# A change to a kernel

A Trainium2 kernel in Tile. Each change is traced through the code before it is run; then its result is given, and at the end why.

## The inputs

From the reference program:

~~~python
D_MODEL = 1024
BATCH = 1
SEQ = 1024
DEPTH = 1
N_ATT_HEADS = 4
ATT_DK = 64
ATT_DV = 2 * ATT_DK
ATT_QK_W = N_ATT_HEADS * 2 * ATT_DK
ATT_V_W = N_ATT_HEADS * ATT_DV
Q_BLOCK = 128
CHUNK = 128
SGU_GROUPS = 4
SGU_GROUP_DIM = 128
SGU_W = SGU_GROUPS * SGU_GROUP_DIM
IN_W = 2 * ATT_QK_W + ATT_V_W + 2 * SGU_W
BRANCH_W = ATT_V_W + SGU_W
N_EXPERTS = 16
CAP_FACTOR = 2
D_FF_EXPERT = 2048
EPS = 1e-6
kernel_name = "hybrid_diffattn_sgu_ec_moe_encoder"
_drawn_inputs = setup_inputs
def setup_inputs(seed: int = 0) -> dict:
    key = jax.random.key(seed)
    ks = jax.random.split(key, 24)
    f32 = jnp.float32
    L, D = DEPTH, D_MODEL
    nrm = lambda k, shape, scale: jax.random.normal(k, shape, f32) * scale
    return {
        "x": jax.random.normal(ks[0], (BATCH, SEQ, D), f32),
        "norm_mix_g": 1.0 + nrm(ks[1], (L, D), 0.02),
        "w_in": nrm(ks[2], (L, D, IN_W), D ** -0.5),
        "w_gate": nrm(ks[3], (L, D, 2 * D), D ** -0.5),
        "b_gate": nrm(ks[4], (L, 2 * D), 0.02),
        "lam_q1": nrm(ks[5], (L, ATT_DK), 0.1),
        "lam_k1": nrm(ks[6], (L, ATT_DK), 0.1),
        "lam_q2": nrm(ks[7], (L, ATT_DK), 0.1),
        "lam_k2": nrm(ks[8], (L, ATT_DK), 0.1),
        "subln_g": 1.0 + nrm(ks[9], (L, ATT_DV), 0.02),
        "sgu_ln_g": 1.0 + nrm(ks[10], (L, SGU_W), 0.02),
        "sgu_ln_b": nrm(ks[11], (L, SGU_W), 0.02),
        "sgu_w": nrm(ks[12], (L, SGU_GROUPS, CHUNK, CHUNK), CHUNK ** -0.5),
        "sgu_b": 1.0 + nrm(ks[13], (L, SGU_GROUPS, CHUNK), 0.02),
        "w_branch": nrm(ks[14], (L, BRANCH_W, D), (BRANCH_W // 2) ** -0.5),
        "w_out": nrm(ks[15], (L, D, D), D ** -0.5),
        "norm_ffn_g": 1.0 + nrm(ks[16], (L, D), 0.02),
        "w_router": nrm(ks[17], (L, D, N_EXPERTS), D ** -0.5),
        "w_e_gate": nrm(ks[18], (L, N_EXPERTS, D, D_FF_EXPERT), D ** -0.5),
        "w_e_up": nrm(ks[19], (L, N_EXPERTS, D, D_FF_EXPERT), D ** -0.5),
        "w_e_down": nrm(ks[20], (L, N_EXPERTS, D_FF_EXPERT, D), D_FF_EXPERT ** -0.5),
        "final_norm_g": 1.0 + nrm(ks[21], (D,), 0.02),
    }
def setup_inputs(seed=0):
    import zlib
    import numpy as np
    out = dict(_drawn_inputs(seed))
    spreads = {}
    factors = {'b_gate': 8.0,
     'lam_q1': 8.0,
     'lam_k2': 3.091,
     'subln_g': 5.011,
     'sgu_ln_g': 6.726,
     'sgu_ln_b': 7.367,
     'sgu_b': 7.644,
     'norm_ffn_g': 4.49,
     'final_norm_g': 2.749}
    for name, (base, spread) in spreads.items():
        noise = np.random.default_rng([zlib.crc32(name.encode()), seed]).standard_normal(out[name].shape)
        drawn = base * np.exp(spread * noise) if base else spread * noise
        out[name] = __import__('jax').numpy.asarray(drawn.astype(out[name].dtype))
    for name, factor in factors.items():
        out[name] = (out[name] * factor).astype(out[name].dtype)
    return out
~~~

## The kernel

This version passes the check below. Lines that stand in the diff are not repeated here, as marked.

~~~python
import math
from contextlib import ExitStack
import concourse.bass as bass
import concourse.tile as tile
from concourse import mybir
from concourse._compat import with_exitstack
F32 = mybir.dt.float32
F32R = mybir.dt.float32r
BF = mybir.dt.bfloat16
I32 = mybir.dt.int32
AF = mybir.ActivationFunctionType
OP = mybir.AluOpType
AX = mybir.AxisListType
S, D = 1024, 1024
H = 4
# ... lines 16 to 22 stand in the diff
    return ap.bitcast(F32)
@with_exitstack
def block_kernel(ctx, tc, x, wpre, wexp, cols, rows, sguw, out):
    nc = tc.nc
    ctx.enter_context(tc.manual_schedule())
# ... lines 28 to 37 stand in the diff
        return psp.tile(list(shape), F32, name=name, tag="t", bufs=2)
    mm = nc.tensor.matmul
    raw, hi, lo = {}, {}, {}
# ... lines 41 to 47 stand in the diff
    def split(i):
        h = slot([128, 1024], F32R, "whi")
        l = slot([128, 1024], F32R, "wlo")
        r = raw.pop(i)
        nc.scalar.activation(h, r, AF.Copy)
        nc.vector.tensor_sub(l, r, f32(h))
        hi[i], lo[i] = h, l
    def advance(i, sa, ra):
        while state["load"] <= min(i + ra, NPIECE - 1):
            load(state["load"])
            state["load"] += 1
        while state["split"] <= min(i + sa, NPIECE - 1):
            split(state["split"])
            state["split"] += 1
    def take(i):
        return hi.pop(i), lo.pop(i)
    colt = cst.tile([128, 33 + 128], F32, name="colt")
    nc.gpsimd.dma_start(colt, cols)
    g_mix, b_gate, g_sub, g_ffn = colt[:, 0:8], colt[:, 8:24], colt[:, 24:25], colt[:, 25:33]
    w_r = colt[:, 33:161].rearrange("p (k e) -> p k e", k=8)
    ramp = cst.tile([128, 128], F32, name="ramp")
    nc.gpsimd.iota(ramp, pattern=[[1, 128]], base=0, channel_multiplier=-1,
                   allow_small_or_imprecise_dtypes=True)
    ident = cst.tile([128, 128], F32, name="ident")
    nc.vector.tensor_scalar(ident, ramp, 0.0, None, op0=OP.is_equal)
    tri = cst.tile([128, 128], BF, name="tri")
    nc.vector.tensor_scalar(tri, ramp, 0.0, None, op0=OP.is_ge)
    ones_b = cst.tile([128, 128], BF, name="ones_b")
    nc.vector.memset(ones_b, 1.0)
    ones_f = cst.tile([128, 128], F32, name="ones_f")
    nc.vector.memset(ones_f, 1.0)
    slots_f = cst.tile([128, 128], F32, name="slots_f")
    nc.gpsimd.iota(slots_f, pattern=[[1, 128]], base=1, channel_multiplier=0,
                   allow_small_or_imprecise_dtypes=True)
    stat = cst.tile([128, 8, 8], F32, name="stat")
    acc_d = drm.tile([S, D], F32, name="acc_d")
    h2_d = drm.tile([S, D], F32, name="h2_d")
    gate_d = drm.tile([16, 128, 1024], F32, name="gate_d")
    stk_d = drm.tile([10, 128, 1024], F32R, name="stk_d")
    def bcast_row(t, lo_, n):
        nc.gpsimd.dma_start(t, bass.AP(tensor=rows.tensor, offset=rows.offset + lo_, ap=[[0, 128], [1, n]]))
    def rstd_of(dst, ssq, n, eng=None):
        nc.vector.tensor_scalar(dst, ssq, 1.0 / n, EPS, op0=OP.mult, op1=OP.add)
        nc.vector.reciprocal(dst, dst)
        nc.scalar.activation(dst, dst, AF.Sqrt)
    xt = []
    for t in range(8):
        v = slot([128, 1024], F32, "x")
        nc.sync.dma_start(v, x[t * 128:(t + 1) * 128, :])
# ... lines 97 to 116 stand in the diff
                nc.tensor.transpose(p[:, j * 128:(j + 1) * 128], xt[4 * n + j][:, k * 128:(k + 1) * 128], ident)
            h_, l_ = hT[k][0][:, n * 512:(n + 1) * 512], hT[k][1][:, n * 512:(n + 1) * 512]
            nc.scalar.activation(h_, p, AF.Copy, scale=g_mix[:, k:k + 1])
            nc.vector.scalar_tensor_tensor(l_, p, g_mix[:, k:k + 1], f32(h_), op0=OP.mult, op1=OP.subtract)
    def gemm_t(p, w, rh, halves=(0, 1), cut=lambda w, k: w[:, k * 128:(k + 1) * 128], nk=8):
        wh, wl = w
        for ns in (halves if isinstance(halves[0], tuple) else (halves,)):
            for k in range(nk):
                rhh, rhl = rh[k]
                for a, b, first, last in ((wh, rhh, k == 0, False), (wh, rhl, False, False),
                                          (wl, rhh, False, k == nk - 1)):
                    for n in ns:
                        mm(p[:, n * 512:(n + 1) * 512], cut(a, k), b[:, n * 512:(n + 1) * 512],
                           start=first, stop=last)
    def gemm_n(p, lhs, ws):
        for k in range(8):
            lh, ll = lhs(k)
            wh, wl = ws[k // 2]
            wh, wl = wh[:, (k % 2) * 512:(k % 2 + 1) * 512], wl[:, (k % 2) * 512:(k % 2 + 1) * 512]
# ... lines 136 to 155 stand in the diff
        p = pbig("psn")
        v = slot([128, 2, 512], F32, "sn")
        for j in range(2):
            t = 2 * tp + j
            gemm_n(p[:, j * 512:(j + 1) * 512], col_tok(t), ws)
            nc.scalar.activation(v[:, j], p[:, j * 512:(j + 1) * 512], AF.Gelu, accum_out=stat[:, 2, t:t + 1])
            nc.vector.tensor_scalar(stat[:, 3, t:t + 1], stat[:, 2, t:t + 1], -1.0 / 512, None, op0=OP.mult)
            nc.vector.tensor_scalar(v[:, j], v[:, j], stat[:, 3, t:t + 1], None, op0=OP.add)
            jk = slot([128, 512], F32, "junk")
            nc.scalar.activation(jk, v[:, j], AF.Square, accum_out=stat[:, 4, t:t + 1])
        sn.append(v)
    ws = None
    rstd_of(stat[:, 5, :], stat[:, 4, :], 512)
    for t in range(8):
        v = sn[t // 2][:, t % 2]
        nc.vector.scalar_tensor_tensor(v, v, stat[:, 5, t:t + 1], lng[:, 0], op0=OP.mult, op1=OP.mult)
        nc.vector.tensor_add(v, v, lng[:, 1])
    lam = cst.tile([128, 4], F32, name="lam")
    lj = cst.tile([128, 64], F32, name="lj")
    for j in range(2):
        o = 512 + 128 * j
        nc.vector.scalar_tensor_tensor(lj, sgub[:, o:o + 64], 1.0, sgub[:, o + 64:o + 128], op0=OP.mult,
                                       op1=OP.mult, accum_out=lam[:, j:j + 1])
    def gate_block(b):
        advance(PG + b, SA, RA)
        p = pbig("pg")
        gemm_t(p, take(PG + b), hT)
        g = slot([128, 1024], F32, "gst")
        nc.scalar.activation(g, p, AF.Sigmoid, bias=b_gate[:, b:b + 1])
        nc.gpsimd.dma_start(gate_d[b], g)
    for b in range(2):
        gate_block(b)
    bT = uT
    for g in range(4):
        p = pbig("pz")
        for c in range(8):
            mm(p[:, c * 128:(c + 1) * 128], sn[c // 2][:, c % 2, g * 128:(g + 1) * 128], swt[:, g, :],
               start=True, stop=True)
        z = slot([128, 8, 128], F32, "z")
        nc.vector.tensor_tensor(z, p.rearrange("p (c t) -> p c t", c=8),
                                sgub[:, None, g * 128:(g + 1) * 128].to_broadcast([128, 8, 128]), op=OP.add)
        nc.vector.tensor_mul(uT[g], uT[g], z.rearrange("p c t -> p (c t)"))
    for b in range(2, 16):
        gate_block(b)
# ... lines 200 to 206 stand in the diff
        p = pbig("pv")
        for j in range(2):
            gemm_n(p[:, j * 512:(j + 1) * 512], col_tok(2 * tp + j), ws)
        vh, vl = slot([128, 2, 512], F32R, "vh"), slot([128, 2, 512], F32R, "vl")
        pr = p.rearrange("p (a c) -> p a c", a=2)
        nc.scalar.activation(vh, pr, AF.Copy)
        nc.vector.tensor_sub(vl, pr, f32(vh))
        vv.append((vh, vl))
    ws = None
    stk = {}
    for h in range(H):
        Q = [slot([128, 1024], F32R, f"Q{c}") for c in range(2)]
        K = [slot([128, 1024], F32R, f"K{c}") for c in range(2)]
        LQ = slot([128, 1024], F32R, "LQ")
        LK = slot([128, 1024], F32R, "LK")
        for j, (dst, lw, sc) in enumerate(((Q, LQ, 0.125), (K, LK, 1.0))):
            advance(PQK + 2 * h + j, SA, RA)
            p = pbig("pqk")
            gemm_t(p, take(PQK + 2 * h + j), hT)
            for c in range(2):
                r, o = slice(64 * c, 64 * c + 64), slice(64 - 64 * c, 128 - 64 * c)
                nc.scalar.activation(dst[c][r], p[r], AF.Copy, scale=sc)
                nc.vector.scalar_tensor_tensor(lw[r], p[r], sc, f32(dst[c][r]), op0=OP.mult, op1=OP.subtract)
                nc.gpsimd.dma_start(dst[c][o], dst[c][r] if j == 0 else lw[r])
        st = [Q[0], Q[1], K[0], K[1], LQ]
        if h >= 2:
            for j in range(5):
                nc.gpsimd.dma_start(stk_d[(h - 2) * 5 + j], st[j])
# ... lines 235 to 255 stand in the diff
            r = slice(64 * c, 64 * c + 64)
            qs = slice(qt * 128, qt * 128 + 128)
            for n in range(2):
# ... lines 259 to 321 stand in the diff
        nc.scalar.activation(bh, bT[g], AF.Copy)
        nc.vector.tensor_sub(bl, bT[g], f32(bh))
        bhl.append((bh, bl))
    bT = uT = None
# ... lines 326 to 342 stand in the diff
    def gate_in(b):
        g = slot([128, 1024], F32, "gin")
        nc.sync.dma_start(g, gate_d[b])
        return g
    mx = []
    for dt in range(8):
        if dt % 2 == 0:
            advance(PBS + dt // 2, SA, RA)
            w = take(PBS + dt // 2)
        m = gate_in(8 + dt)
        p = pbig("pys")
        gemm_t(p, w, bhl, nk=4, cut=lambda w, k, o=(dt % 2) * 512: w[:, o + k * 128:o + (k + 1) * 128])
        nc.vector.tensor_mul(m, m, p)
        mx.append(m)
        if dt % 2 == 0:
            subln(dt // 2)
    oT = bhl = None
    mT = []
    for dt in range(8):
        if dt % 2 == 0:
            advance(PBA + dt // 2, SA, RA)
            w = take(PBA + dt // 2)
        ga = gate_in(dt)
        p = pbig("pya")
        gemm_t(p, w, ahl, nk=4, cut=lambda w, k, o=(dt % 2) * 512: w[:, o + k * 128:o + (k + 1) * 128])
        nc.vector.tensor_mul(ga, ga, p)
        nc.vector.tensor_add(ga, ga, mx[dt])
        mx[dt] = None
        mh, ml = slot([128, 1024], F32R, "mh"), slot([128, 1024], F32R, "ml")
        nc.scalar.activation(mh, ga, AF.Copy)
        nc.vector.tensor_sub(ml, ga, f32(mh))
        mT.append((mh, ml))
    ahl = None
    gfb = slot([128, 1024], F32, "gfb")
    bcast_row(gfb, 1792, 1024)
    wr = cst.tile([128, 8, 16], F32, name="wr")
    nc.vector.tensor_tensor(wr, w_r, g_ffn[:, :, None].to_broadcast([128, 8, 16]), op=OP.mult)
    advance(PO, 7, 8)
    wo = [take(PO + k) for k in range(8)]
    aff = cst.tile([128, 8, 16], F32, name="aff")
    topv = None
    theta = cst.tile([16, 1], F32, name="theta")
    def sorted_list(src):
        dst = sml.tile([16, 128], F32, name="srt", bufs=2)
        cur = src
        for r in range(16):
            nc.vector.max(dst[:, 8 * r:8 * r + 8], cur)
            if r < 15:
                nx = sml.tile([16, 128], F32, name="srw", bufs=2)
                nc.vector.match_replace(nx, dst[:, 8 * r:8 * r + 8], cur, -3.0e38)
                cur = nx
        return dst
    def bitonic(m):
        d = 64
        while d:
            nx = sml.tile([16, 128], F32, name="bit", bufs=3)
            a = m.rearrange("p (b two d) -> p b two d", two=2, d=d)
            b = nx.rearrange("p (b two d) -> p b two d", two=2, d=d)
            nc.vector.tensor_tensor(b[:, :, 0], a[:, :, 0], a[:, :, 1], op=OP.max)
            nc.vector.tensor_tensor(b[:, :, 1], a[:, :, 0], a[:, :, 1], op=OP.min)
# ... lines 403 to 409 stand in the diff
        ts = slice(t * 128, t * 128 + 128)
        for k in range(8):
            (mh, ml), (wh, wl) = mT[k], wo[k]
            for a, b, f, l in ((mh, wh, k == 0, False), (mh, wl, False, False), (ml, wh, False, k == 7)):
                for n in range(2):
# ... lines 415 to 432 stand in the diff
        nc.vector.tensor_reduce(rs[:, 2:3], pl, axis=AX.X, op=OP.max)
        nc.vector.scalar_tensor_tensor(rs[:, 3:4], rs[:, 2:3], -1.0, rs[:, 1:2], op0=OP.mult, op1=OP.mult)
# ... lines 435 to 440 stand in the diff
        row = sml.tile([16, 128], F32, name="row", bufs=2)
        nc.vector.tensor_scalar(row, pt, sg, None, op0=OP.mult)
        srt = sorted_list(row)
        if t == 0:
            topv = srt
        else:
            m = sml.tile([16, 128], F32, name="bit", bufs=3)
            nc.vector.scalar_tensor_tensor(m, srt, -1.0, topv, op0=OP.mult, op1=OP.max)
            if t < 7:
# ... lines 450 to 455 stand in the diff
    thb = cst.tile([128, 16], F32, name="thb")
    nc.vector.tensor_copy(thb, pth)
    thbb = thb[:, None, :].to_broadcast([128, 8, 16])
    gt = cst.tile([128, 8, 16], BF, name="gt")
    eq = cst.tile([128, 8, 16], BF, name="eq")
    nc.vector.tensor_tensor(eq, aff, thbb, op=OP.is_equal)
    nc.vector.tensor_tensor(gt, aff, thbb, op=OP.is_gt)
    def prefix(p, m, last):
        mm(p, tri, m, start=True, stop=False)
        for t in range(1, 8):
            mm(p[:, t:, :], ones_b, m[:, t - 1:t, :].to_broadcast([128, 8 - t, 16]), start=False,
               stop=last and t == 7)
    pc = psml("pc", (128, 8, 16))
    prefix(pc, eq, False)
    for t in range(8):
        mm(pc, ones_b, gt[:, t:t + 1, :].to_broadcast([128, 8, 16]), start=False, stop=(t == 7))
    sel = cst.tile([128, 8, 16], BF, name="sel")
    nc.vector.scalar_tensor_tensor(sel, pc, float(CAP), eq, op0=OP.is_le, op1=OP.mult)
    nc.vector.tensor_add(sel, sel, gt)
    pc2 = psml("pc2", (128, 8, 16))
    prefix(pc2, sel, True)
    slotm = cst.tile([128, 8, 16], F32, name="slotm")
    nc.vector.tensor_tensor(slotm, pc2, sel, op=OP.mult)
    aux = cst.tile([128, 8, 16, 5], BF, name="aux")
    tmp = cst.tile([128, 8, 16], F32, name="auxt")
    nc.gpsimd.iota(aux[:, :, :, 0], pattern=[[1, 8], [0, 16]], base=0, channel_multiplier=0,
                   allow_small_or_imprecise_dtypes=True)
    nc.gpsimd.iota(aux[:, :, :, 1], pattern=[[0, 8], [0, 16]], base=0, channel_multiplier=1,
                   allow_small_or_imprecise_dtypes=True)
    nc.vector.tensor_copy(aux[:, :, :, 2], aff)
    nc.vector.tensor_tensor(tmp, aff, aux[:, :, :, 2], op=OP.subtract)
    nc.vector.tensor_copy(aux[:, :, :, 3], tmp)
    nc.vector.tensor_tensor(aux[:, :, :, 4], tmp, aux[:, :, :, 3], op=OP.subtract)
    IDX, GV, XS, XT, HT, GU = {}, {}, {}, {}, {}, {}
    def prep(e):
        oh = slot([128, 8, 128], BF, "oh")
        nc.vector.tensor_tensor(oh, slots_f[:, None, :].to_broadcast([128, 8, 128]),
                                slotm[:, :, e:e + 1].to_broadcast([128, 8, 128]), op=OP.is_equal)
        pa = psml("pa", (128, 8))
        for t in range(8):
            mm(pa[:, 0:5], oh[:, t, :], aux[:, t, e, :], start=(t == 0), stop=(t == 7))
        ax = sml.tile([128, 8], F32, name="ax", bufs=3)
        nc.vector.tensor_copy(ax[:, 0:5], pa[:, 0:5])
        idx = sml.tile([128, 1], I32, name="idx", bufs=3)
        nc.vector.scalar_tensor_tensor(idx, ax[:, 0:1], 128.0, ax[:, 1:2], op0=OP.mult, op1=OP.add)
        nc.vector.tensor_add(ax[:, 5:6], ax[:, 2:3], ax[:, 3:4])
        nc.vector.tensor_add(ax[:, 6:7], ax[:, 5:6], ax[:, 4:5])
        xs = slot([128, 1024], F32, "xs")
        nc.gpsimd.indirect_dma_start(out=xs, out_offset=None, in_=h2_d[:, :],
                                     in_offset=bass.IndirectOffsetOnAxis(ap=idx[:, :1], axis=0))
        IDX[e], GV[e], XS[e] = idx, ax[:, 6:7], xs
    def xst(e):
        xh, xl = slot([128, 8, 128], F32R, "xh"), slot([128, 8, 128], F32R, "xl")
        for j in range(2):
            pt = psml("pxs", (128, 4, 128))
            for k in range(4):
                nc.tensor.transpose(pt[:, k, :], XS[e][:, (4 * j + k) * 128:(4 * j + k + 1) * 128], ident)
            js = slice(4 * j, 4 * j + 4)
            nc.scalar.activation(xh[:, js], pt, AF.Copy)
            nc.vector.tensor_sub(xl[:, js], pt, f32(xh[:, js]))
# ... lines 516 to 526 stand in the diff
                for n in range(2):
                    mm(p[:, n * 512:(n + 1) * 512], a[:, k, :], b[:, n * 512:(n + 1) * 512], start=f, stop=l)
        hh = slot([128, 2, 512], F32, "hh")
        nc.scalar.activation(hh[:, 0], p[:, 0:512], AF.Silu)
# ... lines 531 to 544 stand in the diff
        base = NPRE + (e * 4 + q) * 12 + 8
        for f in range(4):
            advance(base + f, MSA, MRA)
            wh, wl = take(base + f)
            st, en = q == 0 and f == 0, q == 3 and f == 3
            for a, b, s_, l in ((0, wh, st, False), (0, wl, False, False), (1, wh, False, en)):
                for n in range(2):
                    mm(p[:, n * 512:(n + 1) * 512], ht[:, a, f, :], b[:, n * 512:(n + 1) * 512],
                       start=s_, stop=l)
        if q == 3:
            y = slot([128, 1024], F32, "y")
            nc.scalar.activation(y, p, AF.Copy, scale=GV[e])
            nc.gpsimd.indirect_dma_start(out=acc_d[:, :], out_offset=bass.IndirectOffsetOnAxis(
                ap=IDX[e][:, :1], axis=0), in_=y, in_offset=None, compute_op=OP.add)
            Y.pop(e)
    prep(0)
    xst(0)
# ... lines 562 to 575 stand in the diff
    for t in range(8):
        ts = slice(t * 128, t * 128 + 128)
        v = slot([128, 1024], F32, "fx")
        nc.sync.dma_start(v, acc_d[ts, :])
        j = slot([128, 1024], F32, "fj")
        rs = sml.tile([128, 8], F32, name="rs", bufs=3)
        nc.scalar.activation(j, v, AF.Square, accum_out=rs[:, 0:1])
# ... lines 583 to 588 stand in the diff
    w_in, w_gate, w_br, w_out = a["w_in"][0], a["w_gate"][0], a["w_branch"][0], a["w_out"][0]
    def cols(w):
        return [b.reshape(8, 128, 128).transpose(1, 0, 2).reshape(128, 1024)
                for b in np.split(w, w.shape[1] // 128, axis=1)]
    def wide(w):
        return [w[256 * j:256 * j + 256].reshape(2, 128, 512).transpose(1, 0, 2).reshape(128, 1024)
                for j in range(4)]
    def branch(w):
        v = w.reshape(4, 128, 4, 2, 128).transpose(2, 1, 3, 0, 4)
        return [v[j].reshape(128, 1024) for j in range(4)]
    q, k, v, u, s = (w_in[:, 512 * j:512 * j + 512] for j in range(5))
    qk = [m for pair in zip(cols(q), cols(k)) for m in pair]
    pre = cols(u) + wide(s) + cols(w_gate) + wide(v) + qk + branch(w_br[512:]) + branch(w_br[:512]) \
        + [w_out[128 * j:128 * j + 128] for j in range(8)]
    wpre = np.stack(pre)
    ex = np.empty((E, 4, 12, 128, 1024), w_out.dtype)
    gate, up, down = a["w_e_gate"][0], a["w_e_up"][0], a["w_e_down"][0]
    ex[:, :, :8, :, :512] = gate.reshape(E, 8, 128, 4, 512).transpose(0, 3, 1, 2, 4)
    ex[:, :, :8, :, 512:] = up.reshape(E, 8, 128, 4, 512).transpose(0, 3, 1, 2, 4)
    ex[:, :, 8:] = down.reshape(E, 4, 4, 128, 1024)
    colv = np.concatenate([a["norm_mix_g"][0].reshape(8, 128).T, a["b_gate"][0].reshape(16, 128).T,
                           a["subln_g"][0].reshape(1, 128).T, a["norm_ffn_g"][0].reshape(8, 128).T,
                           a["w_router"][0].reshape(8, 128, 16).transpose(1, 0, 2).reshape(128, 128)], axis=1)
    rowv = np.concatenate([a["sgu_ln_g"][0], a["sgu_ln_b"][0], a["sgu_b"][0].reshape(-1),
                           a["lam_q1"][0], a["lam_k1"][0], a["lam_q2"][0], a["lam_k2"][0],
                           a["norm_ffn_g"][0], a["final_norm_g"]])
    sguw = a["sgu_w"][0].transpose(2, 0, 1)
    return [("x", a["x"][0]), ("wpre", wpre), ("wexp", ex.reshape(E * 48, 128, 1024)), ("cols", colv),
            ("rows", rowv), ("sguw", sguw)]
def kernel(**inputs):
    import numpy as _np
    import concourse.bacc as _bacc
    from concourse.bass_utils import run_bass_kernel_spmd as _run
    nc = _bacc.Bacc("TRN2", target_bir_lowering=False, num_devices=1)
    arrays, args = {}, []
    for name, a in _pack(inputs):
        a = _np.ascontiguousarray(a)
        arrays[name] = a
        args.append(nc.dram_tensor(name, a.shape, mybir.dt.from_np(a.dtype), kind="ExternalInput").ap())
    args.append(nc.dram_tensor("out_0", (S, D), F32, kind="ExternalOutput").ap())
    with tile.TileContext(nc) as tc:
        block_kernel(tc, *args)
    r = _run(nc, [arrays], core_ids=[0])
    return r.results[0]["out_0"].reshape(1, S, D)
~~~

## The check

Each version is built for the chip and then run in the instruction-level simulator with its race detector on. The run must end, and the outputs must be finite and agree with the reference within bounds. A version can fail by a data race, a semaphore race, a deadlock, NaN or inf, wrong values, a read of memory that it has not written, or a refusal by the build. The simulator fills memory that was never written with NaN and refuses most reads of bytes that still belong to an earlier tile. Tile gives a tile its slot at its first write; tiles of one tag take their slots in the order in which the code first writes them, while other ready work may be reordered; a deadlock over slots is found when the kernel is built.

## Change 1, to the kernel above

~~~diff
--- before.py
+++ after.py
@@ -16,7 +16,8 @@
 E, CAP = 16, 128
 EPS = 1e-6
 LAMBDA_INIT = 0.2
-NSLOT = 46
+NSLOT = 37
+NEXTRA = 10
 PU, PS_, PG, PV, PQK, PBS, PBA, PO = 0, 4, 8, 24, 28, 36, 40, 44
 NPRE = 52
 def f32(ap):
@@ -28,10 +29,14 @@
     cst = ctx.enter_context(tc.tile_pool(name="cst", bufs=1))
     big = ctx.enter_context(tc.tile_pool(name="big", bufs=1))
     sml = ctx.enter_context(tc.tile_pool(name="sml", bufs=2))
+    ext = ExitStack()
+    extra = {"pool": ext.enter_context(tc.tile_pool(name="ext0", bufs=1))}
     psp = ctx.enter_context(tc.tile_pool(name="psp", bufs=1, space=bass.MemoryType.PSUM))
     drm = ctx.enter_context(tc.tile_pool(name="drm", bufs=1, space=bass.MemoryType.DRAM))
     def slot(shape, dt, name):
         return big.tile(shape, dt, name=name, tag="s", bufs=NSLOT)
+    def slot2(shape, dt, name):
+        return extra["pool"].tile(shape, dt, name=name, tag="s2", bufs=NEXTRA)
     def pbig(name, shape=(128, 1024)):
         return psp.tile(list(shape), F32, name=name, tag="P", bufs=3)
     def psml(name, shape=(128, 512)):
@@ -41,7 +46,7 @@
     state = {"load": 0, "split": 0}
     NPIECE = NPRE + E * 48
     def load(i):
-        t = slot([128, 1024], F32, "raw")
+        t = (slot2 if i >= NPRE and i % 2 else slot)([128, 1024], F32, "raw")
         src = wpre[i] if i < NPRE else wexp[i - NPRE]
         nc.sync.dma_start(t, src)
         raw[i] = t
@@ -97,20 +102,17 @@
         xt.append(v)
         if t == 3:
             load(0)
-            state["load"] = 1
-    lng = slot([128, 2, 512], F32, "lng")
-    bcast_row(lng, 0, 1024)
-    sgub = slot([128, 768], F32, "sgub")
-    bcast_row(sgub, 1024, 768)
-    swt = slot([128, 4, 128], F32, "swt")
-    nc.gpsimd.dma_start(swt, sguw)
-    hT = [(slot([128, 1024], F32R, "hTh"), slot([128, 1024], F32R, "hTl")) for _ in range(8)]
-    def prep_half(n):
+            load(1)
+            state["load"] = 2
+    hT = [((slot2 if k < 5 else slot)([128, 1024], F32R, "hTh"), (slot2 if k < 5 else slot)([128, 1024], F32R, "hTl"))
+          for k in range(8)]
+    def norm_x(n):
         for t in range(4 * n, 4 * n + 4):
             j = slot([128, 1024], F32, "junk")
             nc.scalar.activation(j, xt[t], AF.Square, accum_out=stat[:, 0, t:t + 1])
             rstd_of(stat[:, 1, t:t + 1], stat[:, 0, t:t + 1], D)
             nc.vector.tensor_scalar(xt[t], xt[t], stat[:, 1, t:t + 1], None, op0=OP.mult)
+    def turn_x(n):
         for k in range(8):
             p = psml("pT") if k % 2 else pbig("pTb", (128, 512))
             for j in range(4):
@@ -136,20 +138,38 @@
             mm(p, lh, wh, start=(k == 0), stop=False)
             mm(p, lh, wl, start=False, stop=False)
             mm(p, ll, wh, start=False, stop=(k == 7))
-    SA, RA = 1, 3
-    prep_half(0)
-    prep_half(1)
+    SA, RA = 2, 5
+    norm_x(0)
+    turn_x(0)
+    advance(PU, 1, 1)
+    w0, w1 = take(PU), take(PU + 1)
+    pu0, pu1 = pbig("pu"), pbig("pu")
+    gemm_t(pu0, w0, hT, halves=(0,))
+    norm_x(1)
+    gemm_t(pu1, w1, hT, halves=(0,))
+    turn_x(1)
+    lng = slot([128, 2, 512], F32, "lng")
+    bcast_row(lng, 0, 1024)
+    sgub = slot([128, 768], F32, "sgub")
+    bcast_row(sgub, 1024, 768)
+    swt = slot([128, 4, 128], F32, "swt")
+    nc.gpsimd.dma_start(swt, sguw)
     uT = []
     for b in range(4):
-        advance(PU + b, SA, RA)
-        p = pbig("pu")
-        gemm_t(p, take(PU + b), hT, halves=((0,), (1,)) if b < 1 else (0, 1))
+        if b < 2:
+            p = (pu0, pu1)[b]
+            gemm_t(p, (w0, w1)[b], hT, halves=(1,))
+        else:
+            advance(PU + b, SA, RA)
+            p = pbig("pu")
+            gemm_t(p, take(PU + b), hT)
         u = slot([128, 1024], F32, "uT")
         nc.scalar.activation(u, p, AF.Gelu)
         uT.append(u)
+    xt = w0 = w1 = None
     def col_tok(t):
         return lambda k: (hT[k][0][:, t * 128:(t + 1) * 128], hT[k][1][:, t * 128:(t + 1) * 128])
-    advance(PS_, 3, 4)
+    advance(PS_, 4, 6)
     ws = [take(PS_ + j) for j in range(4)]
     sn = []
     for tp in range(4):
@@ -200,7 +220,7 @@
     nc.scalar.activation(lam[:, 0:2], lam[:, 0:2], AF.Exp)
     nc.vector.tensor_sub(lam[:, 2:3], lam[:, 1:2], lam[:, 0:1])
     nc.vector.tensor_scalar(lam[:, 2:3], lam[:, 2:3], -LAMBDA_INIT, None, op0=OP.add)
-    advance(PV, 3, 4)
+    advance(PV, 4, 6)
     ws = [take(PV + j) for j in range(4)]
     vv = []
     for tp in range(4):
@@ -235,21 +255,20 @@
         else:
             stk[h] = st
     hT = None
+    ext.close()
+    att = ExitStack()
+    attp = att.enter_context(tc.tile_pool(name="attp", bufs=1))
     oT = []
     steps = [(h, qt) for h in range(H) for qt in range(8)]
-    SC, PR, AA, AT, BIAS, ZZ = {}, {}, {}, {}, {}, {}
-    tabi = cst.tile([128, 1920], F32, name="tabi")
-    nc.gpsimd.iota(tabi, pattern=[[1, 1920]], base=-896, channel_multiplier=-1,
+    PR, AA, AT, ZZ = {}, {}, {}, {}
+    tabs = attp.tile([128, 1920], F32, name="tabs")
+    nc.gpsimd.iota(tabs, pattern=[[1, 1920]], base=-896, channel_multiplier=-1,
                    allow_small_or_imprecise_dtypes=True)
-    nc.scalar.activation(tabi, tabi, AF.Abs)
-    tabs = tabi
-    def st1(i):
+    nc.scalar.activation(tabs, tabs, AF.Abs)
+    ssq = cst.tile([128, 32], F32, name="ssq")
+    def scores(i):
         h, qt = steps[i]
-        if qt == 0:
-            nc.scalar.activation(tabs, tabs, AF.Copy, scale=0.25 if h else -0.25)
         Q0, Q1, K0, K1, LQ = stk[h]
-        zz = sml.tile([128, 8], F32, name="zz", bufs=4)
-        ZZ[i] = zz
         PR[i] = []
         for c, (Qc, Kc) in enumerate(((Q0, K0), (Q1, K1))):
             p = pbig("pS")
@@ -259,63 +278,107 @@
                 ns = slice(n * 512, n * 512 + 512)
                 mm(p[:, ns], Qc[:, qs], Kc[:, ns], start=True, stop=False)
                 mm(p[:, ns], LQ[r, qs], Kc[r, ns], start=False, stop=True)
-            s = slot([128, 1024], F32, "sc")
-            nc.vector.tensor_tensor_reduce(s, p, tabs[:, 896 - qt * 128:1920 - qt * 128], 1.0, -3.0e38,
-                                           op0=OP.add, op1=OP.max, accum_out=zz[:, c:c + 1])
-            nc.vector.tensor_scalar(zz[:, 2 + c:3 + c], zz[:, c:c + 1], -1.0, None, op0=OP.mult)
-            nc.scalar.activation(s, s, AF.Exp, bias=zz[:, 2 + c:3 + c], accum_out=zz[:, 4 + c:5 + c])
-            PR[i].append(s)
-    def st2(i):
-        zz = ZZ.pop(i)
-        p0, p1 = PR.pop(i)
+            PR[i].append(p)
+    def biasmax(i, c):
+        h, qt = steps[i]
+        if c == 0:
+            if qt == 0:
+                nc.scalar.activation(tabs, tabs, AF.Copy, scale=0.25 if h else -0.25)
+            ZZ[i] = sml.tile([128, 8], F32, name="zz", bufs=4)
+        zz = ZZ[i]
+        s = slot([128, 1024], F32, "sc")
+        nc.vector.tensor_tensor_reduce(s, PR[i][c], tabs[:, 896 - qt * 128:1920 - qt * 128], 1.0, -3.0e38,
+                                       op0=OP.add, op1=OP.max, accum_out=zz[:, c:c + 1])
+        nc.vector.tensor_scalar(zz[:, 2 + c:3 + c], zz[:, c:c + 1], -1.0, None, op0=OP.mult)
+        PR[i][c] = s
+    def expo(i, c):
+        zz, s = ZZ[i], PR[i][c]
+        nc.scalar.activation(s, s, AF.Exp, bias=zz[:, 2 + c:3 + c], accum_out=zz[:, 4 + c:5 + c])
+    def recips(i):
+        zz = ZZ[i]
         nc.vector.reciprocal(zz[:, 6:8], zz[:, 4:6])
         nc.vector.tensor_scalar(zz[:, 7:8], zz[:, 7:8], lam[:, 2:3], None, op0=OP.mult)
-        nc.scalar.activation(p0, p0, AF.Copy, scale=zz[:, 6:7])
-        nc.vector.scalar_tensor_tensor(p0, p1, zz[:, 7:8], p0, op0=OP.mult, op1=OP.add)
+        nc.scalar.activation(PR[i][0], PR[i][0], AF.Copy, scale=zz[:, 6:7])
+    def combine(i):
+        p0, p1 = PR.pop(i)
+        nc.vector.scalar_tensor_tensor(p0, p1, ZZ.pop(i)[:, 7:8], p0, op0=OP.mult, op1=OP.add)
         AA[i] = p0
-    def st3(i):
+    def turn(i):
+        a = AA[i]
+        p = pbig("pA", (128, 8, 128))
+        for k in range(8):
+            nc.tensor.transpose(p[:, k, :], a[:, k * 128:(k + 1) * 128], ident)
+        AA[i] = p
+    def a_hi(i):
+        qt = steps[i][1]
+        if qt % 4 == 0:
+            AT[0] = attp.tile([128, 8, 512], F32R, name="aTh", bufs=1)
+            AT[1] = attp.tile([128, 8, 512], F32R, name="aTl", bufs=1)
+        q4 = (qt % 4) * 128
+        nc.scalar.activation(AT[0][:, :, q4:q4 + 128], AA[i], AF.Copy)
+    def a_lo(i):
+        q4 = (steps[i][1] % 4) * 128
+        nc.vector.tensor_sub(AT[1][:, :, q4:q4 + 128], AA.pop(i), f32(AT[0][:, :, q4:q4 + 128]))
+    def av(i):
         h, qt = steps[i]
-        a = AA.pop(i)
-        if qt % 4 == 0:
-            AT[0] = [slot([128, 2, 512], F32R, "aTh") for _ in range(4)]
-            AT[1] = [slot([128, 2, 512], F32R, "aTl") for _ in range(4)]
-        q4 = (qt % 4) * 128
+        if qt % 4 != 3:
+            return
+        if qt == 3:
+            oT.append(slot([128, 1024], F32, "oT"))
+        p = psml("pO")
+        hs = slice(h * 128, h * 128 + 128)
+        for k in range(8):
+            vh, vl = vv[k // 2][0][:, k % 2, hs], vv[k // 2][1][:, k % 2, hs]
+            ah, al = AT[0][:, k, :], AT[1][:, k, :]
+            mm(p, vh, ah, start=(k == 0), stop=False)
+            mm(p, vl, ah, start=False, stop=False)
+            mm(p, vh, al, start=False, stop=(k == 7))
+        o = oT[h][:, (qt // 4) * 512:(qt // 4) * 512 + 512]
+        nc.scalar.activation(o, p, AF.Copy)
+        sq = slot([128, 512], F32, "sq")
+        nc.scalar.activation(sq, p, AF.Square)
+        p2 = psml("pq", (128, 4))
         for j in range(4):
-            p = psml("pA")
-            for kk in range(2):
-                k = 2 * j + kk
-                nc.tensor.transpose(p[:, kk * 128:(kk + 1) * 128], a[:, k * 128:(k + 1) * 128], ident)
-            pr = p[:, 0:256].rearrange("p (a q) -> p a q", a=2)
-            th, tl = AT[0][j][:, :, q4:q4 + 128], AT[1][j][:, :, q4:q4 + 128]
-            nc.scalar.activation(th, pr, AF.Copy)
-            nc.vector.tensor_sub(tl, pr, f32(th))
-        if qt % 4 == 3:
-            if qt == 3:
-                oT.append(slot([128, 1024], F32, "oT"))
-            p = psml("pO")
-            hs = slice(h * 128, h * 128 + 128)
-            for k in range(8):
-                vh, vl = vv[k // 2][0][:, k % 2, hs], vv[k // 2][1][:, k % 2, hs]
-                ah, al = AT[0][k // 2][:, k % 2, :], AT[1][k // 2][:, k % 2, :]
-                mm(p, vh, ah, start=(k == 0), stop=False)
-                mm(p, vh, al, start=False, stop=False)
-                mm(p, vl, ah, start=False, stop=(k == 7))
-            nc.scalar.activation(oT[h][:, (qt // 4) * 512:(qt // 4) * 512 + 512], p, AF.Copy)
-            if qt == 7:
-                stk.pop(h)
-                if h < 2:
-                    stk[h + 2] = [slot([128, 1024], F32R, f"ST{j}") for j in range(5)]
-                    for j in range(5):
-                        nc.gpsimd.dma_start(stk[h + 2][j], stk_d[h * 5 + j])
+            mm(p2[:, j:j + 1], sq[:, j * 128:(j + 1) * 128], ones_f[:, 0:1], start=True, stop=True)
+        nc.vector.tensor_copy(ssq[:, h * 8 + (qt // 4) * 4:h * 8 + (qt // 4) * 4 + 4], p2)
+        if qt == 7:
+            stk.pop(h)
+            if h < 2:
+                stk[h + 2] = [slot([128, 1024], F32R, f"ST{j}") for j in range(5)]
+                for j in range(5):
+                    nc.gpsimd.dma_start(stk[h + 2][j], stk_d[h * 5 + j])
     n = len(steps)
-    for i in range(-1, n + 1):
+    scores(0)
+    biasmax(0, 0)
+    expo(0, 0)
+    biasmax(0, 1)
+    expo(0, 1)
+    for i in range(n + 1):
+        if i > 0:
+            av_i = i - 2
+        if i < n:
+            recips(i)
         if i + 1 < n:
-            st1(i + 1)
-        if 0 <= i < n:
-            st2(i)
-        if 0 <= i - 1 < n:
-            st3(i - 1)
+            scores(i + 1)
+        if i > 0:
+            turn(i - 1)
+        if i + 1 < n:
+            biasmax(i + 1, 0)
+            expo(i + 1, 0)
+            biasmax(i + 1, 1)
+        if i > 0:
+            a_hi(i - 1)
+        if i + 1 < n:
+            expo(i + 1, 1)
+        if i < n:
+            combine(i)
+        if i > 0:
+            a_lo(i - 1)
+            av(i - 1)
     vv = None
+    att.close()
+    moe = ExitStack()
+    extra["pool"] = moe.enter_context(tc.tile_pool(name="ext1", bufs=1))
     bhl = []
     for g in range(4):
         bh, bl = slot([128, 1024], F32R, "bh"), slot([128, 1024], F32R, "bl")
@@ -326,17 +389,15 @@
     g_sub8 = cst.tile([128, 1], F32, name="g_sub8")
     nc.vector.tensor_scalar(g_sub8, g_sub, 1.0 - LAMBDA_INIT, None, op0=OP.mult)
     ahl = []
+    rstd_of(ssq, ssq, 128)
     def subln(h):
         ah, al = slot([128, 1024], F32R, "ah"), slot([128, 1024], F32R, "al")
         sq = slot([128, 1024], F32, "sq")
-        nc.scalar.activation(sq, oT[h], AF.Square)
         p = pbig("pss")
-        for n in range(2):
-            mm(p[:, n * 512:(n + 1) * 512], ones_f, sq[:, n * 512:(n + 1) * 512], start=True, stop=True)
-        nc.vector.tensor_scalar(sq, p, 1.0 / 128, EPS, op0=OP.mult, op1=OP.add)
-        nc.vector.reciprocal(sq, sq)
-        nc.scalar.activation(sq, sq, AF.Sqrt)
-        nc.vector.scalar_tensor_tensor(sq, oT[h], g_sub8, sq, op0=OP.mult, op1=OP.mult)
+        for j in range(8):
+            nc.tensor.transpose(p[:, j * 128:(j + 1) * 128], ssq[:, h * 8 + j:h * 8 + j + 1].to_broadcast([128, 128]),
+                                ident)
+        nc.vector.scalar_tensor_tensor(sq, oT[h], g_sub8, p, op0=OP.mult, op1=OP.mult)
         nc.scalar.activation(ah, sq, AF.Copy)
         nc.vector.tensor_sub(al, sq, f32(ah))
         ahl.append((ah, al))
@@ -403,7 +464,8 @@
             m = nx
             d //= 2
         return m
-    for t in range(8):
+    X2, RS = {}, {}
+    def out_mm(t):
         xr = slot([128, 1024], F32, "xr")
         nc.sync.dma_start(xr, x[t * 128:(t + 1) * 128, :])
         p = pbig("po")
@@ -415,18 +477,28 @@
                     mm(p[:, n * 512:(n + 1) * 512], a[:, ts], b[:, n * 512:(n + 1) * 512], start=f, stop=l)
         nc.vector.tensor_add(xr, xr, p)
         nc.gpsimd.dma_start(acc_d[ts, :], xr)
+        X2[t] = xr
+    def norm2(t):
+        ts = slice(t * 128, t * 128 + 128)
+        xr = X2[t]
         h2 = slot([128, 1024], F32, "h2")
         rs = sml.tile([128, 8], F32, name="rs", bufs=3)
         nc.scalar.activation(h2, xr, AF.Square, accum_out=rs[:, 0:1])
         rstd_of(rs[:, 1:2], rs[:, 0:1], D)
         nc.vector.scalar_tensor_tensor(h2, xr, rs[:, 1:2], gfb, op0=OP.mult, op1=OP.mult)
         nc.gpsimd.dma_start(h2_d[ts, :], h2)
+        RS[t] = rs
+    RT = {}
+    def route_a(t):
+        xr = X2[t]
         xT = slot([128, 8, 128], F32, "xT")
-        for j in range(2):
-            pt = psml("pxT", (128, 4, 128))
-            for k in range(4):
-                nc.tensor.transpose(pt[:, k, :], xr[:, (4 * j + k) * 128:(4 * j + k + 1) * 128], ident)
-            nc.scalar.activation(xT[:, 4 * j:4 * j + 4, :], pt, AF.Copy)
+        pt = pbig("pxT", (128, 8, 128))
+        for k in range(8):
+            nc.tensor.transpose(pt[:, k, :], xr[:, k * 128:(k + 1) * 128], ident)
+        nc.scalar.activation(xT, pt, AF.Copy)
+        RT[t] = xT
+    def route_b(t):
+        rs, xT = RS.pop(t), RT.pop(t)
         pl = psml("pl", (128, 16))
         for k in range(8):
             mm(pl, xT[:, k, :], wr[:, k, :], start=(k == 0), stop=(k == 7))
@@ -435,6 +507,9 @@
         nc.scalar.activation(aff[:, t, :], pl, AF.Exp, bias=rs[:, 3:4], scale=rs[:, 1:2], accum_out=rs[:, 4:5])
         nc.vector.reciprocal(rs[:, 5:6], rs[:, 4:5])
         nc.vector.tensor_scalar(aff[:, t, :], aff[:, t, :], rs[:, 5:6], None, op0=OP.mult)
+        RT[t] = None
+    def route_c(t):
+        nonlocal topv
         pt = psml("paT", (16, 128))
         nc.tensor.transpose(pt, aff[:, t, :], ident)
         sg = 1.0 if t == 0 else -1.0
@@ -450,6 +525,18 @@
                 topv = bitonic(m)
             else:
                 nc.vector.tensor_reduce(theta, m, axis=AX.X, op=OP.min)
+    for t in range(10):
+        if t < 8:
+            out_mm(t)
+        if 1 <= t < 9:
+            route_a(t - 1)
+            norm2(t - 1)
+            if t == 8:
+                route_b(7)
+        if 2 <= t:
+            if t < 9:
+                route_b(t - 2)
+            route_c(t - 2)
     mT = wo = None
     pth = psml("pth", (128, 16))
     nc.tensor.transpose(pth, theta.to_broadcast([16, 128]), ident[:16, :16])
@@ -516,11 +603,13 @@
         XS.pop(e)
         XT[e] = (xh, xl)
     MSA, MRA = 6, 24
-    def gu(e, q):
+    def gu(e, q, mid):
         xh, xl = XT[e]
         p = pbig("pgu")
         base = NPRE + (e * 4 + q) * 12
         for k in range(8):
+            if k == 4:
+                mid()
             advance(base + k, MSA, MRA)
             wh, wl = take(base + k)
             for a, b, f, l in ((xh, wh, k == 0, False), (xh, wl, False, False), (xl, wh, False, k == 7)):
@@ -531,14 +620,17 @@
         nc.vector.tensor_mul(hh[:, 1], hh[:, 0], p[:, 512:1024])
         HT[e, q] = hh
     Y = {}
-    def down(e, q):
-        hh = HT.pop((e, q))
+    def turn_h(e, q):
+        hh = HT[e, q]
         pt = psml("pht", (128, 4, 128))
         for f in range(4):
             nc.tensor.transpose(pt[:, f, :], hh[:, 1, f * 128:(f + 1) * 128], ident)
         ht = slot([128, 2, 4, 128], F32R, "ht")
         nc.scalar.activation(ht[:, 0], pt, AF.Copy)
         nc.vector.tensor_sub(ht[:, 1], pt, f32(ht[:, 0]))
+        HT[e, q] = ht
+    def down(e, q):
+        ht = HT.pop((e, q))
         if q == 0:
             Y[e] = pbig("py")
         p = Y[e]
@@ -562,14 +654,18 @@
     prev = None
     for e in range(E):
         for q in range(4):
-            gu(e, q)
-            if q == 0 and e + 1 < E:
-                prep(e + 1)
-            if q == 2 and e + 1 < E:
-                xst(e + 1)
+            def mid():
+                if prev:
+                    turn_h(*prev)
+                if q == 2 and e + 1 < E:
+                    xst(e + 1)
+                if q == 0 and e + 1 < E:
+                    prep(e + 1)
+            gu(e, q, mid)
             if prev:
                 down(*prev)
             prev = (e, q)
+    turn_h(*prev)
     down(*prev)
     gn = slot([128, 1024], F32, "gn")
     bcast_row(gn, 2816, 1024)
@@ -583,6 +679,7 @@
         rstd_of(rs[:, 1:2], rs[:, 0:1], D)
         nc.vector.scalar_tensor_tensor(j, v, rs[:, 1:2], gn, op0=OP.mult, op1=OP.mult)
         nc.scalar.dma_start(out[ts, :], j)
+    moe.close()
 def _pack(inputs):
     import numpy as np
     a = {k: np.asarray(v) for k, v in inputs.items()}
~~~

### Trace

1. Hunks in order.
- `NSLOT` 46→37 (tag "s", 4 KiB slots); `NEXTRA = 10`.
- New pool `ext0` on stack `ext`; `slot2` uses tag "s2".
- `load`: odd expert pieces go to "s2".
- Prologue: `load(1)` added; `hT[0..4]` in "s2"; `prep_half` split into `norm_x` and `turn_x`.
- `pu0`, `pu1` (tag "P", bufs=3) are allocated between `turn_x(0)` and `turn_x(1)`; `SA, RA = 2, 5`; `lng/sgub/swt` move later.
- `advance(PS_, 4, 6)`, `advance(PV, 4, 6)`.
- Attention: `ext.close()`, pool `attp` (`tabs`, `aTh`, `aTl`), `pA` moves to "P", new `ssq`, `pq` in "t", new pool `ext1`.
- `subln` transposes `ssq` columns.
- Output loop split into `out_mm/route_a/norm2/route_b/route_c`; `pxT` moves to "P".
- MoE: `mid()` inside `gu`, `turn_h` split from `down`; `moe.close()`.

2. SBUF total per partition. First phase: 37×4 + 10×4 = 188 KiB, against 184 KiB plus the 7.5 KiB `tabi` before. Attention: 148 + 7.5 + 16 + 16 = 187.5 KiB, if `ext0` is freed by `ext.close()`. MoE: 188 KiB. No phase exceeds the old 191.5 KiB. PSUM stays at 3×2 banks for "P" and 2 banks for "t", 8 in all.

3. Tag "P" in the prologue. `turn_x` takes `pbig("pTb")` for k = 0, 2, 4, 6. `turn_x(0)` uses four tiles, each freed after its activation and `scalar_tensor_tensor`. `pu0` is first written by `gemm_t(pu0, ..., halves=(0,))`, and `pu1` likewise. Both live until the `Gelu` in the b loop, which needs half 1 and so `turn_x(1)`. Can `turn_x(1)` get a slot? One of three is left. Tile k=0 is freed by reads needing only itself and `g_mix`; then k=2, 4, 6 take the free slot in turn. Slots are given at first write from the free pool, so no cycle forms. `start=first` for n=1 clears only bank 1 of `pu0`; the Trainium skill, "PSUM — Partial Sum Buffer", states the zero region is the 2 KiB bank holding the output, so half 0 keeps its data.

4. `advance(PU, 1, 1)`: `state["load"] = 2`, so nothing loads; splits 0 and 1 run, and `take(0)`, `take(1)` find them. At b=2, `advance(2, 2, 5)` loads 2..7 and splits 2..4. Indices are consistent.

5. Tag "s" in the first phase, 37 slots. `hT` holds 6 (k=5..7), "s2" holds exactly 10. At `turn_x(1)`: xt[4..7] 4, w0/w1 4, hT 6, junk; well under 37. At the v projection: hT 6, uT 4, `ws` 8, piece 28 split 2, raws 29, 30, `vv` growing to 8, `sgub` 1: 31. In the head loop at h=1: hT 6, uT 4, vv 8, stk[0] 5, six Q/K tiles, giving 29. `advance(30, 2, 5)` has splits 30..32 (6) and raws 33..35 (3): 38 nominal. Does this deadlock? Per tag, first writes follow code order. Before Q of h=1 is first written come load 35, split 32 and the gemm on piece 30. That gemm needs no new "s" slot and frees 2. Before it: 23 + hi/lo 30, 31 (4) + raws 32..35 (4) + split 32 (2) = 33. After it: 23 + 4 + 3 = 30, plus Q0, LQ, Q1 = 33. j=1: load 36 gives 34, split 33 gives 36 then 35; the gemm frees 2, 33; K0, LK, K1 give 36; LK frees after its DMAs, 35.

6. h=2 starts with hT 6, uT 4, vv 8, stk 10 = 28, hi/lo 32, 33 (4) and raws 34, 35, 36 (3): 35. `advance(32, 2, 5)`: load 37 gives 36. The gemm on piece 32 needs only a "P" slot, so it can run and free 2: 34. Split 34 takes 2 and frees 1: 35. Q0, LQ give 37. Q1 is needed next. The gemm on piece 33 needs only its hi/lo, `hT` and a "P" tile; its `pqk` is the next "P" tile in order and two slots are free. If Tile runs it early, it frees 2.

7. Can it run early? Other ready work may be reordered, and the `pqk` order is kept. A correction on Q1: within c=0, `nc.gpsimd.dma_start(dst[c][o], ...)` writes Q0, so Q1 is first written at c=1, as counted. After the gemm on 33: 35, Q1 36, load 38 gives 37. Split 35 needs `h` and `l`. What remains to free? Gemm 34 (head 3, Q) needs a "P" tile: the Q `pqk` of h=2 is freed once Q1 and LQ are written, so a slot exists; it frees 2, giving 35. Split 35: 37, raw freed, 36. K0 gives 37. LK is needed. Gemm 35 needs a "P" tile: live are K of h=2 and Q of h=3, one free; it frees 2: 35. LK, K1: 37. The stores to `stk_d` and the LK DMAs free 6: 31.

8. h=3, with gemms 34, 35 done. Live: 28 + raws 36, 37, 38. Load 39: 32. Split 36: 33. Q0, LQ, Q1: 36. Load 40: 37. Split 37 needs 2 slots. What frees? Piece 36 is consumed only after attention. With all `hT` readers finished (gemm 35 is the last), the 6 hT slots are released, so the true count is 31. Split 37: 32; K0, LK, K1: 35; stores free 6. This passes only through early gemms. In strict code order on TensorE, `tc.manual_schedule()` matters: in step 6 the gemm on 32 follows split 34 in code but on another engine, so it is not blocked; in step 7 gemm 34 waits behind no "s" slot on TensorE. The Trainium skill says that Tile still allocates the tiles under `manual_schedule`, but not in which order they take their slots.

9. Attention. Live: uT 4, vv 8, stk 10, hi/lo 36, 37 (4), raws 38..40 (3) = 29. `sc` tiles: step i holds 2, i+1 adds 2, `AA[i-1]` frees at `turn`: about 33, oT up to 4, sq 1. At `av(7)` stk[2] takes 5 after stk[0] was released by `scores(7)`. At h=3 stk[2] is gone. Peak at h=1..2: 29 + 4 + oT 2–3 + sq = 37 at most; `sc` frees through combine and turn. "P": two `pS` plus `pA` = 3; `biasmax` frees `pS`. `tabs` is rescaled at qt=0 after the previous head's biasmax. `aTh` bufs=1: `av` precedes the next `a_hi`.

10. `ssq`: `mm(p2[:, j:j+1], sq block, ones_f[:, 0:1], start=True)` gives the per-token sum over dv; later starts clear bits, not data. All 32 columns are written before `rstd_of(ssq, ssq, 128)`. The broadcast transpose places the token's rstd along columns, matching `oT`.

11. Routing: t=8 runs `route_b(7)` before `route_b(6)`; `rs` bufs=3 holds 6 and 7; `route_c` stays ordered 0..7. MoE: "P" holds `py` and one or two `pgu`; `turn_h(prev)` precedes `down(prev)`. "s2" raws are split in order, and "s" carries 14 hi/lo, about 9 raws and transients.

12. No race, unwritten read or value fault follows from the printed lines. The riskiest place is the tag "s" count reaching 37 at h=2, closed only by gemms on pieces 32–35 running ahead. If the manual schedule takes slots in code order, Q1/K of h=2 cannot be placed and the build reports a deadlock: in code order the count at K of h=2 is 28 + 4 + 3 + 6 = 41. The printed `tc.manual_schedule()` points to code order, so deadlock is forecast.

Verdict before the run: it deadlocks (chance of passing: 42 in 100).

### Result

The version deadlocked.

~~~text
DeadlockException: Deadlock detected!
Tile h2_4821 (needed by I-4823, InstActivation from kernel.py::486) is waiting for a slot of tag 's' of pool 'big' (bufs=37); all of that tag's slots are held by gfb_4594, mh_4341, mh_4374, mh_4413, mh_4446, mh_4485, mh_4518, mh_4557, mh_4590, ml_4342, ml_4375, ml_4414, ml_4447, ml_4486, ml_4519, ml_4558, ml_4591, raw_4604, whi_4452, whi_4524, whi_4606, whi_4610, whi_4614, whi_4618, whi_4622, whi_4626, wlo_4453, wlo_4525, wlo_4607, wlo_4611, wlo_4615, wlo_4619, wlo_4623, wlo_4627, xT_4810, xr_4685, xr_4757.
If the tiles on a line above must be live at the same time, raise bufs= for their tag or give some of them another tag.
  line 726, in kernel: with tile.TileContext(nc) as tc:
~~~

## Trying a fix

The message's 37 holders are 16 `mh`/`ml`, 16 `whi`/`wlo`, `gfb`, one `raw` (piece 52), `xr` of t=1 and t=2, and `xT_4810` of t=1. Tile numbers advance 72 from the `xr` of t=1 to that of t=2, and `h2_4821` is the next "s" tile after `xT_4810` of t=1, so it belongs to `norm2(1)`. Its `Square` precedes the `Exp` of `route_b(0)` on ScalarE. `route_c(0)` transposes that result before `route_b(1)` on TensorE can free `xT_4810`, which closes a cycle. The split into `route_a`/`norm2`/`route_b` with `NSLOT` 37 set it off. `ext1` is empty here, so `xT` and `h2` belong in "s2". The first expert advance repeats the slip: it loads 53 to 76, twelve odd pieces for ten "s2" slots, before any split. A smaller first fill mends it.

~~~diff
--- before.py
+++ after.py
@@ -482,5 +482,5 @@
         ts = slice(t * 128, t * 128 + 128)
         xr = X2[t]
-        h2 = slot([128, 1024], F32, "h2")
+        h2 = slot2([128, 1024], F32, "h2")
         rs = sml.tile([128, 8], F32, name="rs", bufs=3)
         nc.scalar.activation(h2, xr, AF.Square, accum_out=rs[:, 0:1])
@@ -492,5 +492,5 @@
     def route_a(t):
         xr = X2[t]
-        xT = slot([128, 8, 128], F32, "xT")
+        xT = slot2([128, 8, 128], F32, "xT")
         pt = pbig("pxT", (128, 8, 128))
         for k in range(8):
@@ -652,4 +652,5 @@
     prep(0)
     xst(0)
+    advance(NPRE, MSA, 20)
     prev = None
     for e in range(E):
~~~

Tag "s" then holds 34 fixed tiles and two or three `xr`, at most 37; "s2" holds a few `xT` and `h2`. The first fill loads ten odd pieces, 53 to 71, and its splits free three before 73 is needed. No space is added. The expert loop remains tight: at q=2, k=4 the recount reaches 37 of 37. A value fault in the new attention code could also have been hidden, so success is likely but not sure. Chance of passing: 70 in 100.

The patched version deadlocked.

~~~text
DeadlockException: Deadlock detected!
Tile raw_6151 (needed by I-6152, InstDMACopy from kernel.py::51) is waiting for a slot of tag 's2' of pool 'ext1' (bufs=10); all of that tag's slots are held by raw_5981, raw_5985, raw_5989, raw_6022, raw_6026, raw_6036, raw_6060, raw_6105, raw_6129, raw_6147.
If the tiles on a line above must be live at the same time, raise bufs= for their tag or give some of them another tag.
  line 727, in kernel: with tile.TileContext(nc) as tc:
~~~

### A second try, on top of the first

The first fault is gone: the build has passed the output loop and stands in the expert loop, where a second fault that the first one hid now shows. The first fill was mended, but not the jump between quarters. `gu(0, 0)` ends at piece 59, with splits done to 65 and loads to 83. `gu(0, 1)` starts at piece 64, because `down` takes 60 to 63. Its first `advance` loads 84 to 88 before splitting 66. The ten holders are the odd pieces 67 to 85, and `raw_6151` is piece 87. It needs the split of 67, whose `whi` and `wlo` stand after raws of tag "s" in code order, behind 87 on the sync queue. At each jump `MRA` 24 asks eleven odd raws of `NEXTRA` 10; 22 asks ten.

~~~diff
--- before.py
+++ after.py
@@ -603,5 +603,5 @@
         XS.pop(e)
         XT[e] = (xh, xl)
-    MSA, MRA = 6, 24
+    MSA, MRA = 6, 22
     def gu(e, q, mid):
         xh, xl = XT[e]
~~~

With `MRA` 22 a jump at piece i holds odd raws i+3 to i+21, ten, and inside a quarter at most nine. Tag "s" also loses one even raw, so the recounted peak at q=2, k=4 falls from 37 to 36. The first fill still holds ten odd pieces. Every later first write then fits in code order. What remains is a value or race fault that both deadlocks hid. Chance of passing: 82 in 100.

The patched version passed the check.

The run confirms that no slot deadlock remains and that the values pass; the patched version was not run on a chip. It does not prove the `advance(NPRE, MSA, 20)` line, which no run tested alone. The patch cures the fault for the check. It gives up two pieces of prefetch depth, `MRA` 24 to 22. Interleaving loads and splits inside `advance` would be another place to mend the jump.

## Why change 1 failed

The message states the rule: a tile's first write waits while every slot of its tag is held. A wait becomes a deadlock when the last reader of each holder stands behind the waiting write. With 46 slots, the 34 tiles kept through the output loop left 12 spare, and that loop was not skewed.

The second fault follows the same rule in "s2". `advance` writes all its loads before any of its splits, so where the splits' `whi` and `wlo` stand after a raw of tag "s" that is behind the waiting load on the sync queue, "s2" must hold every unsplit raw that falls to it at the largest step of the piece index. In the expert loop that step is the jump over the four `down` pieces. Before the change all raws shared the 46 slots of tag "s"; the parity rule in `load` put half of the expert raws under a limit of 10.

On a chip. The build stops while the instructions are being ordered, so no program exists and nothing reaches a chip.

The trace in hindsight. The trace reached deadlock by a wrong cause. Step 12 decided it: "Q1/K of h=2 cannot be placed" is false, since the build got through the head loop and attention and stopped at `h2` in `norm2`. Its sum of 41 rested on a guess about `tc.manual_schedule()`. The result settles the doubt of steps 6 to 8: those tiles were placed, and the patched version leaves the head loop alone. Step 5 counts "`sgub` 1: 31"; its last read precedes gate blocks 2 to 15, so the count is 30. Step 11 made no count of tag "s" for the output loop, where 34 + 4 = 38 exceeds 37. It noted that "s2" raws "are split in order" but did not count them at the first expert `advance`, where 12 exceeds 10, or at the jump between quarters, where 11 does. Its "14 hi/lo" for tag "s" is false after the first quarter: the four `down` pieces of the quarter before are split and still held, which adds 8 tiles and makes 22.

To carry over. When a change lowers `bufs` of a shared tag, splits off a second tag or skews a loop into stages, count each tag's live tiles in every phase: resident weights, prefetched pieces, also where the piece index jumps, and the tiles of each overlapped stage. Where the count passes `bufs`, follow each holder's last reader to see whether it stands behind the waiting write.
